# A change to a kernel

A Trainium2 kernel in raw Bass. Each change is traced through the code before it is run; then its result is given, and at the end why.

## The inputs

From the reference program:

~~~python
D_MODEL = 1024
BATCH = 1
SEQ = 256
DEPTH = 2
CONV_CH = 512
CONV_K = 3
GLA_HEADS = 4
GLA_DK = 64
GLA_DV = 128
GLA_KW = GLA_HEADS * GLA_DK
GLA_VW = GLA_HEADS * GLA_DV
GLA_RANK = 16
GLA_TAU = 16.0
GLA_CHUNK = 64
N_BRANCH = 2
IN_SIZES = (CONV_CH, CONV_CH, CONV_CH, GLA_KW, GLA_KW, GLA_VW, GLA_VW, GLA_RANK, D_MODEL, D_MODEL)
IN_COLS = 3 * CONV_CH + 2 * GLA_KW + 2 * GLA_VW + GLA_RANK + 2 * D_MODEL
D_FF = 2816
N_EXPERTS = 8
TOP_K = 2
D_FF_EXPERT = 3584
N_DENSE = (DEPTH + 1) // 2
N_MOE = DEPTH // 2
EPS = 1e-6
kernel_name = "hybrid_conv_gla_moe_block"
_drawn_inputs = setup_inputs
def setup_inputs(seed: int = 0) -> dict:
    key = jax.random.key(seed)
    ks = jax.random.split(key, 24)
    f32 = jnp.float32
    def nrm(k, shape, fan_in):
        return jax.random.normal(k, shape, f32) * (fan_in ** -0.5)
    def gain(k, shape):
        return 1.0 + 0.02 * jax.random.normal(k, shape, f32)
    return {
        "x": jax.random.normal(ks[0], (BATCH, SEQ, D_MODEL), f32),
        "ln1_g": gain(ks[1], (DEPTH, D_MODEL)),
        "w_in": nrm(ks[2], (DEPTH, D_MODEL, IN_COLS), D_MODEL),
        "w_a2": nrm(ks[3], (DEPTH, GLA_RANK, GLA_KW), GLA_RANK),
        "b_a": 0.1 * jax.random.normal(ks[4], (DEPTH, GLA_KW), f32),
        "conv_w": nrm(ks[5], (DEPTH, CONV_K, CONV_CH), CONV_K),
        "gla_norm_g": gain(ks[6], (DEPTH, GLA_DV)),
        "w_branch": nrm(ks[7], (DEPTH, N_BRANCH, CONV_CH, D_MODEL), CONV_CH),
        "w_out": nrm(ks[8], (DEPTH, D_MODEL, D_MODEL), D_MODEL),
        "ln2_g": gain(ks[9], (DEPTH, D_MODEL)),
        "ffn_w_gate": nrm(ks[10], (N_DENSE, D_MODEL, D_FF), D_MODEL),
        "ffn_w_up": nrm(ks[11], (N_DENSE, D_MODEL, D_FF), D_MODEL),
        "ffn_w_down": nrm(ks[12], (N_DENSE, D_FF, D_MODEL), D_FF),
        "w_router": nrm(ks[13], (N_MOE, D_MODEL, N_EXPERTS), D_MODEL),
        "moe_w_gate": nrm(ks[14], (N_MOE, N_EXPERTS, D_MODEL, D_FF_EXPERT), D_MODEL),
        "moe_w_up": nrm(ks[15], (N_MOE, N_EXPERTS, D_MODEL, D_FF_EXPERT), D_MODEL),
        "moe_w_down": nrm(ks[16], (N_MOE, N_EXPERTS, D_FF_EXPERT, D_MODEL), D_FF_EXPERT),
        "final_g": gain(ks[17], (D_MODEL,)),
    }
def setup_inputs(seed=0):
    import zlib
    import numpy as np
    out = dict(_drawn_inputs(seed))
    spreads = {}
    factors = {}
    for name, (base, spread) in spreads.items():
        noise = np.random.default_rng([zlib.crc32(name.encode()), seed]).standard_normal(out[name].shape)
        drawn = base * np.exp(spread * noise) if base else spread * noise
        out[name] = __import__('jax').numpy.asarray(drawn.astype(out[name].dtype))
    for name, factor in factors.items():
        out[name] = (out[name] * factor).astype(out[name].dtype)
    return out
~~~

## The kernel

This version passes the check below. Parts that the changes do not touch are left out, as marked.

~~~python
from contextlib import ExitStack
import numpy as np
import concourse.bass as bass
from concourse import mybir
F32 = mybir.dt.float32
F32R = mybir.dt.float32r
I32 = mybir.dt.int32
F16 = mybir.dt.float16
BF16 = mybir.dt.bfloat16
ALU = mybir.AluOpType
ACT = mybir.ActivationFunctionType
AX = mybir.AxisListType
P = 128
D = 1024
SEQ = 256
TB = SEQ // P
KT = D // P
DEPTH = 2
# ... lines 19 to 21 left out
HEADS = 4
DK = 64
DV = 128
KW = HEADS * DK
VW = HEADS * DV
HP = HEADS // 2
RANK = 16
TAU = 16.0
L = 64
# ... lines 31 to 38 left out
CHUNK = 2048
PIECE = CHUNK // 2
R = 6
H = 6
C_X, C_GB, C_GC = 0, CONV, 2 * CONV
C_Q = 3 * CONV
C_K = C_Q + KW
C_V = C_K + KW
# ... lines 47 to 50 left out
WIN = ([("v0", C_V), ("v1", C_V), ("q", C_Q), ("k", C_K), ("xc0", C_X), ("xc1", C_X + 256),
# ... lines 52 to 59 left out
UNIT = {name: n for n, name in enumerate(UNIT_NAMES)}
# ... lines 61 to 67 stand in the diff
ESTEPS = FFE // WIDTH
BLOCKS = WIDTH // P
PAIR = 2
DOWN = BLOCKS // PAIR
# ... lines 72 to 80 left out
SLOTS = 96
GROUPS = SLOTS // 32
# ... lines 83 to 86 left out
Y_BANK = [6, 7, 0]
SCAT_BANK = [[1, 2, 3, 4], [5, 6, 0, 7]]
QUARTERS = 4
QW = D // QUARTERS
MIX_BASE = [0, MIX_PIECES + FFN_PIECES]
FFN_BASE = MIX_PIECES
MOE_BASE = 2 * MIX_PIECES + FFN_PIECES
assert MAIN == NE * ITEM and MOE_BASE // 2 % R == RING_FIRST and PAIR * D == CHUNK
def place(i, n):
# ... lines 96 to 100 left out
    old = len(range(slot, MAIN, RING))
# ... lines 102 to 109 stand in the diff
K_SUM = K_LESS + NE * NE
K_END = K_SUM + NE
# ... lines 112 to 114 left out
def constants():
# ... lines 116 to 130 left out
    c[:, K_SUM:K_SUM + NE] = a[:, None] % 32 == e[None, :]
# ... lines 132 to 138 stand in the diff
            return ctx.enter_context(nc.sbuf_tensor(name, shape, dt))
        def sem(name):
            return ctx.enter_context(nc.semaphore(name))
        banks = ctx.enter_context(nc.psum_tensor("banks", [P, 8, 512], F32))
        bank = [banks[:, n, :] for n in range(8)]
        WORK = 16904
        mem = sb("mem", [P, R * CHUNK + WORK])
        def raw(slot, first=0, size=CHUNK):
            if isinstance(slot, int):
                return mem[:, slot * CHUNK + first:slot * CHUNK + first + size]
            return mem[:, bass.ds(slot * CHUNK + first, size)]
        w_hi = sb("w_hi", [P, H, PIECE], F32R)
        w_lo = sb("w_lo", [P, H, PIECE], F32R)
        const = sb("const", [P, K_END])
        x = sb("x", [P, TB, D])
        gain = sb("gain", [P, D])
        xt_hi = sb("xt_hi", [P, KT, SEQ], F32R)
        xt_lo = sb("xt_lo", [P, KT, SEQ], F32R)
        area = sb("area", [P, 5632], F32R)
# ... lines 158 to 165 left out
        hn_rows = nc.dram_tensor("hn_rows", (SEQ * QUARTERS, QW), F32, kind="Internal").ap()
# ... lines 167 to 172 stand in the diff
        wr_gain = sb("wr_gain", [P, KT, NE])
        tri_b, ones_b, mask_b = sb("tri_b", [P, P], BF16), sb("ones_b", [P, P], BF16), sb("mask_b", [P, TB, NE], BF16)
        own_b, own_beats = sb("own_b", [P, TB], BF16), sb("own_beats", [P, TB, NE + 1])
        def carve(at, *shape):
            n = int(np.prod(shape))
            flat = mem[:, R * CHUNK + at:R * CHUNK + at + n]
            if len(shape) == 1:
                return flat
            names = "abcd"[:len(shape)]
            spec = f"p ({' '.join(names)}) -> p {' '.join(names)}"
            return flat.rearrange(spec, **dict(zip(names, shape)))
        qT, kT = carve(0, HP, SEQ), carve(512, HP, SEQ)
# ... lines 185 to 194 left out
        sc = carve(10496, TB, HEADS, L)
# ... lines 196 to 211 stand in the diff
        wr_wide = carve(11272 + SEQ, KT, 32)
# ... lines 213 to 233 left out
        glag = sb("glag", [P, DEPTH, DV])
# ... lines 235 to 240 stand in the diff
        gates = sb("gates", [P, TB, MAX_ITEMS + 1])
# ... lines 242 to 244 left out
        ident = const[:, K_ID:K_ID + P]
        minus_half = sb("minus_half", [P, HEADS])
        first_in, half_made = [sem("first_in0"), sem("first_in1")], sem("half_made")
# ... lines 248 to 254 stand in the diff
        half_used = sem("half_used")
        hi_done, lo_done, piece_used = sem("hi_done"), sem("lo_done"), sem("piece_used")
        turned = sem("turned")
        y_full = sem("y_full")
        x_new = sem("x_new")
        sq_done, hn_done = sem("sq_done"), sem("hn_done")
        sq_own = sem("sq_own")
        sq_half, ms_done, rs_done, oms_done, ors_done = (
            sem(n) for n in ("sq_half", "ms_done", "rs_done", "oms_done", "ors_done"))
        th_done, tl_done = sem("th_done"), sem("tl_done")
        dve_step, act_step, pool_step = sem("dve_step"), sem("act_step"), sem("pool_step")
        al_done, z_full, z_read, abs_done, log_done, b_done = (sem(n) for n in (
            "al_done", "z_full", "z_read", "abs_done", "log_done", "b_done"))
        q_done, k_done, v_done, xc_done, silu_done, gate_done, gs_done = (sem(n) for n in (
            "q_done", "k_done", "v_done", "xc_done", "silu_done", "gate_done", "gs_done"))
# ... lines 270 to 280 left out
        wr_made, wide_made, lgt_full, lgt_read, lg_full, dif_done, pex_done, own_made, own_full, mask_done, rank_full, routed, init_done = (
            sem(n) for n in ("wr_made", "wide_made", "lgt_full", "lgt_read", "lg_full", "dif_done", "pex_done", "own_made", "own_full", "mask_done",
                             "rank_full", "routed", "init_done"))
# ... lines 284 to 297 left out
        def turns(ap, parts=2):
            return ap.rearrange("p (b a) -> p a b", b=parts)
        def unturned(ap, blocks=1):
            return ap.rearrange("p (m a b) -> p m b a", m=blocks, b=2)
# ... lines 302 to 306 left out
        def halves(ap):
            return ap.rearrange("p m (b a) -> p m b a", b=2)
        def later(ap, size):
            return ap.rearrange("p (n s m) -> p n s m", s=2, m=size)[:, :, 1, :]
        def unit_read(l, name):
# ... lines 312 to 315 left out
                return {"xc": xc_done, "gc": gc_done, "gb": ya_made, "go": silu_done}[kind], 2 * l + n + 1
# ... lines 317 to 323 stand in the diff
        block = ctx.enter_context(nc.Block())
        @block.sync
        def _(sp):
            def load(c, src, wait=None):
                if wait is not None:
                    sp.wait_ge(lo_done, wait)
                elif c >= R:
                    sp.wait_ge(lo_done, 2 * (c - R) + 2)
                dst = raw(c % R).rearrange("p (k n) -> p k n", k=src.shape[1])
                sp.dma_start(dst, src).then_inc(raw_in[c % R], 16)
# ... lines 334 to 353 stand in the diff
                    if l == 0 and n < 2:
# ... lines 355 to 382 left out
            def load_item(i, e, free):
# ... lines 384 to 395 left out
                for s in range(ESTEPS):
                    for n in range(DOWN):
                        f = s * WIDTH + PAIR * P * n
                        put(D_AT[s] + n, PAIR * D, of(ed_d)[f:f + PAIR * P, :].rearrange("(p c) d -> p (c d)", c=PAIR))
# ... lines 400 to 406 stand in the diff
                    sp.wait_ge(half_used, m - RING + 1)
            def free_extra(i, n):
                late = ITEM % RING
                back = late if n < late else RING
                sp.wait_ge(half_used, ITEM * i + (n - back + 1))
# ... lines 412 to 415 left out
            sp.wait_ge(routed, 1)
            n_items = sp.value_load(items[0:1, 0:1], min_val=NE, max_val=MAX_ITEMS)
            with sp.If(n_items > NE):
                with sp.Fori(NE, n_items) as i:
                    e = sp.value_load(items[0:1, bass.ds(i + 1, 1)], min_val=0, max_val=NE - 1)
# ... lines 421 to 427 stand in the diff
        def _(act):
            cur = [0]
# ... lines 430 to 446 left out
            def until(q):
                while cur[0] < min(q, MOE_BASE):
                    n = cur[0]
                    split(n)
                    cur[0] += 1
            def full(l, name):
                act.wait_ge(piece_used, MIX_BASE[l] + UNIT_PIECES[name])
                return bank[UNIT_BANK[name]]
            def norm_squares(n, parts, done=0):
                for p in parts:
                    if n == 0:
                        act.wait_ge(x_in[p // 2], 16)
                    elif n < 4:
                        act.wait_ge(x_new, 4 * (n - 1) + p + 1)
# ... lines 461 to 467 stand in the diff
                for m in parts:
                    act.wait_ge(turned, NORM_TURNED[n] + m + 1)
                    kk, t = 4 * (m % 2), m // 2
                    dst = x_t if n == 3 else xt_hi
                    nc.scalar.copy(dst[:, kk:kk + 4, t * P:(t + 1) * P],
                                   bank[4 * (n % 2) + m][:, :].rearrange("p (k t) -> p k t", k=4)).then_inc(th_done, 1)
            for l in range(DEPTH):
                base = MIX_BASE[l]
# ... lines 476 to 493 stand in the diff
                    until(base + H - 3)
# ... lines 495 to 499 left out
                    norm_transposed(2, (2, 3))
# ... lines 501 to 522 stand in the diff
                    nc.scalar.copy(halves(cv[:, 2 * n:2 * n + 2, :]), unturned(src[:, :], 2)).then_inc(xc_done, 1)
                for h in range(HP):
                    after(6 + 3 * h)
                    act.wait_ge(expo_done, HP * l + h + 1)
# ... lines 527 to 534 left out
                for n in range(8):
# ... lines 536 to 541 left out
                    src = full(l, name)
                    nc.scalar.activation(halves(gate[:, n // 4, 2 * (n % 4):2 * (n % 4) + 2, :]),
                                         unturned(src[:, :], 2), ACT.Sigmoid).then_inc(gate_done, 1)
                for t in range(TB):
                    act.wait_ge(o_full, TB * l + t + 1)
                    for h in range(HEADS):
                        ins = nc.scalar.activation(yb[:, t, h * DV:(h + 1) * DV], bank[6 + t][:, h * DV:(h + 1) * DV],
                                                   ACT.Square, accum_out=oss[:, t, h:h + 1])
# ... lines 550 to 556 stand in the diff
                    after(22 + n)
                    for m in range(2):
                        act.wait_ge(mg_made, 4 * l + 2 * n + m + 1)
                        kk = 4 * n + 2 * m
                        nc.scalar.copy(xt_hi[:, kk:kk + 2, :], gate[:, 1, kk:kk + 2, :]).then_inc(mg_h, 1)
# ... lines 562 to 664 left out
        def _(dve):
# ... lines 666 to 676 left out
            def until(q):
                while cur[0] < min(q, MOE_BASE):
                    n = cur[0]
                    split(n)
                    cur[0] += 1
            def full(l, name):
                dve.wait_ge(piece_used, MIX_BASE[l] + UNIT_PIECES[name])
                return bank[UNIT_BANK[name]]
            def first_square(n, t):
                dve.wait_ge(sq_done, 4 * n + 2 * t + 1)
                nc.vector.tensor_scalar(ms[:, t:t + 1], ss[:, 2 * t:2 * t + 1], 1.0 / D, EPS, ALU.mult, ALU.add
                                        ).then_inc(sq_half, 1)
            def mean_square(n, t):
                dve.wait_ge(sq_half, 2 * n + t + 1)
                dve.wait_ge(sq_done, 4 * n + 2 * t + 2)
                nc.vector.scalar_tensor_tensor(out=ms[:, t:t + 1], in0=ss[:, 2 * t + 1:2 * t + 2], scalar=1.0 / D,
                                               in1=ms[:, t:t + 1], op0=ALU.mult, op1=ALU.add).then_inc(ms_done, 1)
            def scaled(n, p):
# ... lines 695 to 710 stand in the diff
                kk, own_t = 4 * (m % 2), slice(m // 2 * P, (m // 2 + 1) * P)
                nc.vector.tensor_tensor(xt_lo[:, kk:kk + 4, own_t],
                                        bank[4 * (n % 2) + m][:, :].rearrange("p (k t) -> p k t", k=4),
                                        xt_hi[:, kk:kk + 4, own_t].bitcast(F32), ALU.subtract
                                        ).then_inc(tl_done, 1)
            def residual_add(p, src, n):
                t, cols = p // 2, slice(512 * (p % 2), 512 * (p % 2) + 512)
# ... lines 718 to 737 left out
# ... lines 738 to 744 stand in the diff
                bias = small[:, l, CB * TAPS:CB * TAPS + HP]
# ... lines 746 to 777 stand in the diff
                            dve.wait_ge(y_full, 2 + p)
                        else:
                            dve.wait_ge(piece_used, FFN_BASE + FFN_PIECES)
# ... lines 781 to 797 left out
                    turned_low(2, 2)
# ... lines 799 to 808 stand in the diff
                for h in range(HP):
# ... lines 810 to 812 left out
# ... lines 813 to 828 stand in the diff
                    nc.vector.tensor_copy(tri_b[:, :], const[:, K_TRI:K_TRI + P])
# ... lines 830 to 832 left out
                for n in range(2):
                    after(6 + n)
                    src = full(l, f"gc{n}")
# ... lines 836 to 950 left out
                def add_mixer(p, l=l):
# ... lines 952 to 954 left out
                    else:
                        dve.wait_ge(piece_used, MIX_BASE[l] + MIX_PIECES - 2 + 2 * half)
                    residual_add(p, bank[UNIT_BANK[f"wo{2 * half + t}"]], 2 * l + 1)
                if l == DEPTH - 1:
                    def weighed(p):
# ... lines 960 to 966 stand in the diff
                        dst = hn[:, t, :].rearrange("p (q j r) -> p q j r", q=QUARTERS, r=32)[:, :, 4 * half:4 * half + 4, :]
# ... lines 968 to 1255 left out
        def _(pool):
# ... lines 1257 to 1261 left out
            def root(n, tokens=range(TB)):
                for t in tokens:
                    pool.wait_ge(ms_done, 2 * n + t + 1)
                    nc.gpsimd.tensor_tensor(rs[:, t:t + 1], ms[:, t:t + 1], minus_half[:, 0:1], ALU.pow
                                            ).then_inc(rs_done, 1)
            nc.gpsimd.memset(minus_half[:, :], -0.5).then_inc(half_made, 1)
            nc.gpsimd.memset(ident, 0.0).then_inc(ident_cleared, 1)
            pool.wait_ge(ident_cleared, 1)
            nc.gpsimd.affine_select(out=ident, in_=ident, pattern=[[-1, P]], compare_op=ALU.not_equal, fill=1.0, base=0,
# ... lines 1271 to 1286 stand in the diff
                    for n, m in enumerate(LEVELS):
                        blk = b_h.rearrange("p (a s m) -> p a s m", s=2, m=m)
                        dst = exd[:, n, :].rearrange("p (a s m) -> p a s m", s=2, m=m)
# ... lines 1290 to 1321 left out
                for t in range(TB):
                    pool.wait_ge(oms_done, TB * l + t + 1)
# ... lines 1324 to 1330 stand in the diff
            n_items = pool.value_load(items[0:1, 0:1], min_val=NE, max_val=MAX_ITEMS)
# ... lines 1332 to 1360 left out
        def _(pe):
            def mm(out, lhs, rhs, first=False, last=False):
                return nc.tensor.matmul(out, lhs, rhs, start=first, stop=last, skip_group_check=True)
            def mm3(out, sta, mov, first=False, last=False):
                mm(out, sta[0], mov[0], first)
                mm(out, sta[0], mov[1])
                return mm(out, sta[1], mov[0], False, last)
            def piece(q, done=None):
                pe.wait_ge(lo_done, q + 1 if done is None else done)
                return w_hi[:, q % H, :], w_lo[:, q % H, :]
            def pair(p, f):
                return f(p[0]), f(p[1])
            def claim(l, name):
                n = UNIT[name]
                if n >= 4:
                    pe.wait_ge(*unit_read(l, UNIT_NAMES[n - 4]))
                else:
                    pe.wait_ge(tl_done, 8 * l + n + 1)
# ... lines 1379 to 1385 stand in the diff
                    src = x
                for k in range(4):
                    kk = 4 * j + k
# ... lines 1389 to 1395 stand in the diff
                    for k in range(4):
                        kk = 4 * half + k
                        if ready is not None and kk % 4 == 0:
                            pe.wait_ge(tl_done, ready + 3 + kk // 4)
# ... lines 1400 to 1412 stand in the diff
                for m in range(4):
# ... lines 1414 to 1416 left out
                    ins.then_inc(piece_used, 1)
            def keep_warm(count, out=bank[7]):
# ... lines 1419 to 1464 stand in the diff
# ... lines 1465 to 1472 left out
                for h in range(HP):
                    ins = nc.tensor.matmul(bank[6][:, h * SEQ:(h + 1) * SEQ], wa2[:, l, h * P:(h + 1) * P],
                                           al[0:2 * RANK, :], start=True, stop=True)
# ... lines 1476 to 1483 stand in the diff
                def scores(batch):
                    h, first = batch // 2, 4 * (batch % 2)
                    if batch == 0:
                        pe.wait_ge(v_done, 2 * l + 2)
# ... lines 1488 to 1850 left out
def kernel(**inputs):
# ... lines 1852 to 1858 left out
# ... lines 1859 to 1865 stand in the diff
# ... lines 1866 to 1872 left out
~~~

## The check

Each version is built for the chip and then run in the instruction-level simulator with its race detector on. The run must end, and the outputs must be finite and agree with the reference within bounds. A version can fail by a data race, a semaphore race, a deadlock, NaN or inf, wrong values, a read of memory that it has not written, or a refusal by the build. The simulator fills memory that was never written with NaN and refuses most reads of bytes that still belong to an earlier tile.

## Change 1, to the kernel above

~~~diff
--- before.py
+++ after.py
@@ -61,7 +61,8 @@
 UNIT_BANK = {"v0": 4, "v1": 5, **{name: n % 4 for n, name in enumerate(UNIT_NAMES)}}
 UNIT_PIECES = {**{w[0]: 2 + 2 * n for n, w in enumerate(WIN)}, "v0": 4, "go0": 24, "ya0": 42, "ya1": 42, "ya2": 44, "ya3": 44,
                "yb0": 46, "yb1": 46, "yb2": 48, "yb3": 48}
-N_TURNED = 10
+Y_TURNED = [0, 10]
+NORM_TURNED = [None, 2, 6, 12]
 STEPS = FF // 256
 FFN_PIECES = 6 * STEPS
 WIDTH = FFE // 2
@@ -102,8 +103,10 @@
     return slot, i * (16 * len(mine)) + 16 * (old - NE * len(mine) + mine.index(n) + 1)
 K_ID = 0
 K_BASE = P
-K_TRI, K_ONE, K_IOTA, K_RESET = (K_BASE + P * n for n in range(4))
-K_LVL = K_RESET + SEQ
+K_RESET = K_BASE
+K_REST = K_RESET + SEQ
+K_TRI, K_ONE, K_IOTA = (K_REST + P * n for n in range(3))
+K_LVL = K_IOTA + P
 K_REV = K_LVL + (NL + 1) * L
 K_EID = K_REV + NE
 K_LESS = K_EID + NE
@@ -132,7 +135,7 @@
     c[:, K_ROW:K_ROW + SEQ] = QUARTERS * np.arange(SEQ)[None, :] + a[:, None] // 32
     c[:, K_SLOT:K_SLOT + GROUPS] = 32 * np.arange(GROUPS)[None, :] + a[:, None] % 32 + 1
     return c
-def trunk(nc, x_d, ln1_d, w_in_d, w_al_d, w_a2_d, small_d, gla_g_d, w_br_d, w_out_d, ln2_d, fg_d, fu_d, fd_d,
+def trunk(nc, x_d, xt_d, ln1_d, w_in_d, w_al_d, w_a2_d, small_d, gla_g_d, w_br_d, w_out_d, ln2_d, fg_d, fu_d, fd_d,
           w_r_d, eg_d, eu_d, ed_d, fin_d, const_d, out_d):
     with ExitStack() as ctx:
         def sb(name, shape, dt=F32):
@@ -167,6 +170,7 @@
         y_rows = nc.dram_tensor("y_rows", (LAST * SLOTS, D), F32, kind="Internal").ap()
         key_cols = nc.dram_tensor("key_cols", (KEYS, SEQ), F16, kind="Internal").ap()
         y_out, y_back = gain[:, 0:GROUPS * QW], area[:, 4608:4608 + D].bitcast(F32)
+        x0_hi, x0_lo = (area[:, n * 2048:(n + 1) * 2048].rearrange("p (k t) -> p k t", k=KT) for n in (0, 1))
         al_both = area[:, 4096:4096 + DEPTH * KT * 2 * RANK].rearrange("p (l k r) -> p l k r", l=DEPTH, k=KT)
         zeros = sb("zeros", [P, P], F32R)
         wr_raw = sb("wr_raw", [P, KT * NE + KT])
@@ -196,16 +200,18 @@
         bb, zz, la = carve(11272, HP, SEQ), carve(11784, HP, SEQ), carve(12296, HP, SEQ)
         eb = la
         al_raw = carve(3072, DEPTH, KT, RANK)
-        one_row = carve(3072 + DEPTH * KT * RANK, P)[0:1, :]
         al = carve(10248, SEQ)
         KEPT = WORK - 4096
         assert KEPT >= max(R * CHUNK, 12808)
         hn = carve(KEPT, TB, D)
         gate = carve(KEPT, 2, KT, SEQ)
+        g_xt = carve(KEPT, KT + KT * SEQ)
+        g_cols, x_cols = g_xt[:, 0:KT], g_xt[:, KT:KT + KT * SEQ].rearrange("p (k t) -> p k t", k=KT)
         sg = carve(KEPT + 2048, 512)
         hf = carve(KEPT + 2560, 2, 512)
         rt = carve(KEPT + 3584, 512)
         square_out = [carve(KEPT + 2560, 512), carve(KEPT + 3072, 512)]
+        own_square = rt
         perm = carve(KEPT + 2048, TB, SLOTS)
         x_t = carve(9216, KT, SEQ)
         logit_rows = carve(11272, SEQ)
@@ -235,6 +241,7 @@
         ss = sb("ss", [P, 2 * TB])
         ms = sb("ms", [P, TB])
         rs = sb("rs", [P, TB])
+        rs_row = carve(5600, SEQ)
         oss = sb("oss", [P, TB, HEADS])
         ors = sb("ors", [P, TB, HEADS])
         keys = sb("keys", [P, TB, MAX_ITEMS + 1])
@@ -248,7 +255,12 @@
         params_in = sem("params_in")
         ident_cleared, ident_made, mix_in = sem("ident_cleared"), sem("ident_made"), sem("mix_in")
         x_in = [sem("x_in0"), sem("x_in1")]
-        gain_in, gain_spread = sem("gain_in"), sem("gain_spread")
+        xt_in, second_in = [sem(f"xt_in{n}") for n in range(3)], sem("second_in")
+        first_hi, first_lo = sem("first_hi"), sem("first_lo")
+        rs_full, rs_kept = sem("rs_full"), sem("rs_kept")
+        xn_made, xn_h, xn_l = sem("xn_made"), sem("xn_h"), sem("xn_l")
+        reset_in = sem("reset_in")
+        gain_in = sem("gain_in")
         al_in, al_hi, al_lo, al_full = (sem(n) for n in ("al_in", "al_hi", "al_lo", "al_full"))
         raw_in = [sem(f"raw_in{n}") for n in range(R)]
         moe_in = [sem(f"moe_in{n}") for n in range(RING)]
@@ -317,7 +329,6 @@
             if kind in ("ga", "gr"):
                 return gate_done, 8 * l + 4 * (kind == "gr") + n + 1
             return {"ya": pa_done, "yb": pb_done}[kind], 4 * l + n + 1
-        NORM_TURNED = [N_TURNED * (n // 2) + 6 * (n % 2) for n in range(4)]
         LOGIT_BANK = (3, 1)
         SUM_BANK = (3, 6)
         RANK_BANK = (5, 7)
@@ -334,20 +345,29 @@
             def rows(w, k0, nk, c0, ncol):
                 return w[k0 * P:(k0 + nk) * P, c0:c0 + ncol].rearrange("(k p) n -> p k n", p=P)
             def load_gain(n, src):
-                sp.wait_ge(hn_done, 4 * n)
+                if n > 1:
+                    sp.wait_ge(hn_done, 4 * (n - 1))
                 sp.dma_start(gain[:, :], src.partition_broadcast(P)).then_inc(gain_in, 16)
-            sp.dma_start(gain[0:1, :], ln1_d[0:1, :]).then_inc(gain_in, 16)
-            sp.dma_start(x[:, 0, :], x_d[0, 0:P, :]).then_inc(x_in[0], 16)
             def unit_rows(l, n):
                 name, col = WIN[n]
                 if name in BY_TOKEN:
                     return rows(w_in_d[l], 4 * int(name[-1]), 4, col, 512)
                 return rows(w_in_d[l], 0, KT, col, 256)
-            for part, landed in ((0, first_in[0]), (1, raw_in[0]), (2, first_in[1]), (3, raw_in[1])):
-                dst = raw(part // 2, part % 2 * PIECE, PIECE).rearrange("p (k n) -> p k n", k=2)
-                sp.dma_start(dst, rows(w_in_d[0], 2 * part, 2, C_V, 512)).then_inc(landed, 16)
-                if part == 0:
-                    sp.dma_start(x[:, 1, :], x_d[0, P:2 * P, :]).then_inc(x_in[1], 16)
+            def columns(n, first, end):
+                sp.dma_start(g_xt[:, first:end], xt_d[:, first:end]).then_inc(xt_in[n], 16)
+            def value_rows(k0, nk, landed):
+                dst = raw(k0 // 4, k0 % 4 * 512, 512 * nk).rearrange("p (k n) -> p k n", k=nk)
+                sp.dma_start(dst, rows(w_in_d[0], k0, nk, C_V, 512)).then_inc(landed, 16)
+            columns(0, 0, KT + 2 * SEQ)
+            value_rows(0, 1, first_in[0])
+            value_rows(1, 1, second_in)
+            columns(1, KT + 2 * SEQ, KT + 4 * SEQ)
+            value_rows(2, 2, raw_in[0])
+            columns(2, KT + 4 * SEQ, KT + 8 * SEQ)
+            value_rows(4, 2, first_in[1])
+            value_rows(6, 2, raw_in[1])
+            for t in range(TB):
+                sp.dma_start(x[:, t, :], x_d[0, t * P:(t + 1) * P, :]).then_inc(x_in[t], 16)
             for l in range(DEPTH):
                 c = MIX_BASE[l] // 2
                 for n in range(len(WIN)):
@@ -400,7 +420,7 @@
             def free_main(i, n):
                 m = ITEM * i + n
                 if m < WORK_SLOTS:
-                    sp.wait_ge(turned, N_TURNED + 6)
+                    sp.wait_ge(turned, Y_TURNED[1] + 2)
                 elif m < RING:
                     sp.wait_ge(lo_done, 2 * (MOE_BASE // 2 - R + m - WORK_SLOTS) + 2)
                 else:
@@ -421,7 +441,7 @@
                     load_item(i, e, lambda n: free_extra(i, n))
             for n in range(2 * TB):
                 t, cols = n // 2, slice(512 * (n % 2), 512 * (n % 2) + 512)
-                sp.wait_ge(hn_done, 4 * 4 + n + 1)
+                sp.wait_ge(hn_done, 4 * 3 + n + 1)
                 sp.dma_start(out_d[0, t * P:(t + 1) * P, cols], hn[:, t, cols]).then_inc(stored, 16)
             sp.wait_ge(stored, 16 * 2 * TB)
         @block.scalar
@@ -461,7 +481,7 @@
                     else:
                         act.wait_ge(scat_done, done + p + 1)
                     cols = slice(512 * (p % 2), 512 * (p % 2) + 512)
-                    junk = square_out[p % 2] if n == 3 else hn[:, p // 2, cols]
+                    junk = square_out[p % 2] if n in (0, 3) else hn[:, p // 2, cols]
                     nc.scalar.activation(junk, x[:, p // 2, cols], ACT.Square,
                                          accum_out=ss[:, p:p + 1]).then_inc(sq_done, 1)
             def norm_transposed(n, parts):
@@ -476,18 +496,32 @@
                 def after(chunk, base=base):
                     until(base + 2 * chunk + 2 + H)
                 if l == 0:
-                    norm_squares(0, (0,))
-                    until(1)
-                    norm_squares(0, (2, 3))
-                    norm_transposed(0, (0,))
+                    def weighed_high(m):
+                        if m < 3:
+                            act.wait_ge(xt_in[m], 16)
+                        for kk in (2 * m, 2 * m + 1):
+                            ins = nc.scalar.mul(x0_hi[:, kk, :], x_cols[:, kk, :], g_cols[:, kk:kk + 1])
+                        ins.then_inc(th_done, 1)
+                    def normed_high(half):
+                        kk = 4 * half
+                        act.wait_ge(xn_made, half + 1)
+                        nc.scalar.copy(xt_hi[:, kk:kk + 4, :], x_cols[:, kk:kk + 4, :]).then_inc(xn_h, 1)
+                    weighed_high(0)
+                    act.wait_ge(first_in[0], 16)
+                    nc.scalar.copy(w_hi[:, 0, 0:512], raw(0, 0, 512)).then_inc(first_hi, 1)
+                    act.wait_ge(second_in, 16)
+                    nc.scalar.copy(w_hi[:, 0, 512:1024], raw(0, 512, 512)).then_inc(hi_done, 1)
+                    cur[0] = 1
+                    weighed_high(1)
                     until(2)
-                    norm_transposed(0, (1,))
-                    until(3)
-                    norm_transposed(0, (2,))
+                    weighed_high(2)
+                    weighed_high(3)
                     until(4)
-                    norm_transposed(0, (3,))
                     act.wait_ge(al_in, 16)
                     nc.scalar.copy(al_both[:, :, :, 0:RANK], al_raw).then_inc(al_hi, 1)
+                    norm_squares(0, (0, 2))
+                    until(H + 1)
+                    normed_high(0)
                     until(H + 2)
                 else:
                     norm_squares(2, (0, 1))
@@ -501,22 +535,29 @@
                     until(base + H)
                 def value(t, l=l):
                     src = full(l, f"v{t}")
+                    if l == 0:
+                        act.wait_ge(rs_done, t + 1)
+                        nc.scalar.mul(halves(v[:, t:t + 1, :]), unturned(src[:, :]), rs[:, t:t + 1]).then_inc(v_done, 1)
+                        return
                     nc.scalar.copy(halves(v[:, t:t + 1, :]), unturned(src[:, :])).then_inc(v_done, 1)
                 act.wait_ge(abs_done, l + 1)
                 step(nc.scalar.activation(la[:, :, :], la[:, :, :], ACT.Exp, scale=-1.0))
                 nc.scalar.activation(la[:, :, :], la[:, :, :], ACT.Ln, bias=1.0).then_inc(log_done, 1)
+                if l == 0:
+                    normed_high(1)
                 after(0)
                 value(0)
                 after(1)
                 value(1)
                 act.wait_ge(b_done, l + 1)
                 nc.scalar.activation(eb[:, :, :], bb[:, :, :], ACT.Exp, scale=1.0 / TAU).then_inc(eb_done, 1)
-                after(2)
-                src = full(l, "q")
-                nc.scalar.mul(halves(qT[:, :, :]), unturned(src[:, :], HP), DK ** -0.5).then_inc(q_done, 1)
-                after(3)
-                src = full(l, "k")
-                nc.scalar.copy(halves(kT[:, :, :]), unturned(src[:, :], HP)).then_inc(k_done, 1)
+                if l:
+                    after(2)
+                    src = full(l, "q")
+                    nc.scalar.mul(halves(qT[:, :, :]), unturned(src[:, :], HP), DK ** -0.5).then_inc(q_done, 1)
+                    after(3)
+                    src = full(l, "k")
+                    nc.scalar.copy(halves(kT[:, :, :]), unturned(src[:, :], HP)).then_inc(k_done, 1)
                 for n in range(2):
                     after(4 + n)
                     src = full(l, f"xc{n}")
@@ -550,7 +591,7 @@
                     ins.then_inc(o_sq, 1)
                 after(20)
                 for n in range(2):
-                    act.wait_ge(turned, N_TURNED * l + 4 + n + 1)
+                    act.wait_ge(turned, Y_TURNED[l] + n + 1)
                     nc.scalar.copy(yb_hi[:, 2 * n:2 * n + 2, :],
                                    bank[4 + n][:, :].rearrange("p (b t) -> p b t", b=2)).then_inc(yt_h, 1)
                 for n in range(2):
@@ -695,16 +736,10 @@
                 t, cols = p // 2, slice(512 * (p % 2), 512 * (p % 2) + 512)
                 if p % 2 == 0:
                     dve.wait_ge(rs_done, 2 * n + t + 1)
-                if n == 0:
-                    if p < 2:
-                        dve.wait_ge(gain_spread, p + 1)
-                    g = bank[6 + p % 2][:, :]
-                else:
-                    if p == 0:
-                        dve.wait_ge(gain_in, 16 * (n + 1))
-                    g = gain[:, cols]
+                if p == 0:
+                    dve.wait_ge(gain_in, 16 * n)
                 nc.vector.scalar_tensor_tensor(out=hn[:, t, cols], in0=x[:, t, cols], scalar=rs[:, t:t + 1],
-                                               in1=g, op0=ALU.mult, op1=ALU.mult
+                                               in1=gain[:, cols], op0=ALU.mult, op1=ALU.mult
                                                ).then_inc(hn_done, 1)
             def turned_low(n, m):
                 dve.wait_ge(th_done, 4 * n + m + 1)
@@ -738,7 +773,6 @@
             nc.vector.memset(zeros[:, :].bitcast(F32), 0.0).then_inc(init_done, 1)
             nc.vector.memset(keys[:, :, :], 0.0)
             nc.vector.memset(gates[:, :, :], 0.0)
-            nc.vector.memset(one_row, 1.0).then_inc(init_done, 1)
             for l in range(DEPTH):
                 base = MIX_BASE[l]
                 taps = small[:, l, 0:CB * TAPS].rearrange("p (b j) -> p b j", b=CB)
@@ -746,32 +780,54 @@
                 def after(chunk, base=base):
                     until(base + 2 * chunk + 2 + H)
                 if l == 0:
-                    dve.wait_ge(x_in[0], 16)
-                    nc.vector.scalar_tensor_tensor(out=hn[:, 0, 512:1024], in0=x[:, 0, 512:1024], scalar=1.0,
-                                                   in1=x[:, 0, 512:1024], op0=ALU.mult, op1=ALU.mult,
-                                                   accum_out=ss[:, 1:2]).then_inc(sq_own, 1)
-                    first_square(0, 0)
-                    dve.wait_ge(sq_own, 1)
-                    dve.sem_inc(sq_done, 1)
-                    mean_square(0, 0)
-                    scaled(0, 0)
-                    scaled(0, 1)
-                    until(1)
-                    first_square(0, 1)
-                    mean_square(0, 1)
-                    turned_low(0, 0)
-                    scaled(0, 2)
+                    def weighed_low(m):
+                        dve.wait_ge(th_done, m + 1)
+                        for kk in (2 * m, 2 * m + 1):
+                            ins = nc.vector.scalar_tensor_tensor(out=x0_lo[:, kk, :], in0=x_cols[:, kk, :],
+                                                                 scalar=g_cols[:, kk:kk + 1], in1=x0_hi[:, kk, :].bitcast(F32),
+                                                                 op0=ALU.mult, op1=ALU.subtract)
+                        ins.then_inc(tl_done, 1)
+                    def own_half(t):
+                        dve.wait_ge(x_in[t], 16)
+                        nc.vector.scalar_tensor_tensor(out=own_square, in0=x[:, t, 512:1024], scalar=1.0,
+                                                       in1=x[:, t, 512:1024], op0=ALU.mult, op1=ALU.mult,
+                                                       accum_out=ss[:, 2 * t + 1:2 * t + 2]).then_inc(sq_own, 1)
+                        first_square(0, t)
+                        dve.wait_ge(sq_own, t + 1)
+                        dve.sem_inc(sq_done, 1)
+                        mean_square(0, t)
+                    def normed(half):
+                        for kk in range(4 * half, 4 * half + 4):
+                            ins = nc.vector.scalar_tensor_tensor(out=x_cols[:, kk, :], in0=x_cols[:, kk, :],
+                                                                 scalar=g_cols[:, kk:kk + 1], in1=rs_row[:, :],
+                                                                 op0=ALU.mult, op1=ALU.mult)
+                        ins.then_inc(xn_made, 1)
+                    def normed_low(half):
+                        kk = 4 * half
+                        dve.wait_ge(xn_h, half + 1)
+                        nc.vector.tensor_tensor(xt_lo[:, kk:kk + 4, :], x_cols[:, kk:kk + 4, :],
+                                                xt_hi[:, kk:kk + 4, :].bitcast(F32), ALU.subtract).then_inc(xn_l, 1)
+                    weighed_low(0)
+                    dve.wait_ge(first_hi, 1)
+                    nc.vector.tensor_tensor(w_lo[:, 0, 0:512], raw(0, 0, 512), w_hi[:, 0, 0:512].bitcast(F32),
+                                            ALU.subtract).then_inc(first_lo, 1)
+                    dve.wait_ge(hi_done, 1)
+                    nc.vector.tensor_tensor(w_lo[:, 0, 512:1024], raw(0, 512, 512), w_hi[:, 0, 512:1024].bitcast(F32),
+                                            ALU.subtract).then_inc(lo_done, 1)
+                    cur[0] = 1
+                    weighed_low(1)
                     until(2)
-                    turned_low(0, 2)
-                    turned_low(0, 1)
-                    until(3)
-                    scaled(0, 3)
+                    weighed_low(2)
+                    weighed_low(3)
                     until(4)
-                    turned_low(0, 3)
+                    own_half(0)
                     dve.wait_ge(al_hi, 1)
                     nc.vector.tensor_tensor(al_both[:, :, :, RANK:2 * RANK], al_raw, al_both[:, :, :, 0:RANK].bitcast(F32),
                                             ALU.subtract).then_inc(al_lo, 1)
+                    own_half(1)
                     until(H)
+                    dve.wait_ge(rs_full, 1)
+                    nc.vector.tensor_copy(rs_row[:, :], bank[7][:, 0:SEQ]).then_inc(rs_kept, 1)
                 else:
                     def add_ffn(p):
                         if p < 3:
@@ -799,10 +855,16 @@
                     turned_low(2, 3)
                     until(base + H)
                 dve.wait_ge(al_full, l + 1)
-                nc.vector.tensor_copy(al[0:2 * RANK, :].rearrange("p (b a) -> p b a", b=2),
-                                      unturned(bank[UNIT_BANK["alow"]][0:2 * RANK, 0:SEQ])[:, 0, :, :]).then_inc(al_done, 1)
+                al_turned = unturned(bank[UNIT_BANK["alow"]][0:2 * RANK, 0:SEQ])[:, 0, :, :]
+                own_al = al[0:2 * RANK, :].rearrange("p (b a) -> p b a", b=2)
                 if l == 0:
+                    dve.wait_ge(rs_kept, 1)
+                    nc.vector.tensor_tensor(own_al, al_turned, rs_row[0:2 * RANK, :].rearrange("p (b a) -> p b a", b=2),
+                                            ALU.mult).then_inc(al_done, 1)
+                    normed(0)
                     until(H + 1)
+                else:
+                    nc.vector.tensor_copy(own_al, al_turned).then_inc(al_done, 1)
                 dve.wait_ge(z_full, l + 1)
                 if l == 0:
                     dve.wait_ge(mix_in, 48)
@@ -813,16 +875,30 @@
                 dve.wait_ge(z_read, l + 1)
                 nc.vector.scalar_tensor_tensor(out=la[:, :, :], in0=zz[:, :, :], scalar=-1.0, in1=zz[:, :, :],
                                                op0=ALU.mult, op1=ALU.max).then_inc(abs_done, 1)
+                if l == 0:
+                    normed(1)
                 dve.wait_ge(log_done, l + 1)
                 step(nc.vector.scalar_tensor_tensor(out=zz[:, :, :], in0=zz[:, :, :], scalar=0.0, in1=la[:, :, :],
                                                     op0=ALU.min, op1=ALU.subtract))
                 if l == 0:
-                    dve.wait_ge(params_in, 48)
+                    dve.wait_ge(reset_in, 16)
                 for h in range(HP):
                     ins = nc.vector.tensor_tensor_scan(bb[:, h, :], const[:, K_RESET:K_RESET + SEQ], zz[:, h, :],
                                                        0.0, ALU.mult, ALU.add)
                 ins.then_inc(b_done, 1)
                 if l == 0:
+                    normed_low(0)
+                    rs_both = rs_row[:, :].rearrange("p (b a) -> p b a", b=2).unsqueeze(1).to_broadcast([P, HP, 2, SEQ // 2])
+                    after(1)
+                    src = full(l, "q")
+                    nc.vector.scalar_tensor_tensor(out=halves(qT[:, :, :]), in0=unturned(src[:, :], HP), scalar=DK ** -0.5,
+                                                   in1=rs_both, op0=ALU.mult, op1=ALU.mult).then_inc(q_done, 1)
+                    normed_low(1)
+                    after(2)
+                    src = full(l, "k")
+                    nc.vector.tensor_tensor(halves(kT[:, :, :]), unturned(src[:, :], HP), rs_both, ALU.mult).then_inc(k_done, 1)
+                    after(3)
+                    dve.wait_ge(params_in, 48)
                     gain_of = wr_raw[:, KT * NE:KT * NE + KT]
                     nc.vector.tensor_tensor(wr_gain[:, :, :], wr_raw[:, 0:KT * NE].rearrange("p (k e) -> p k e", k=KT),
                                             gain_of.unsqueeze(2).to_broadcast([P, KT, NE]), ALU.mult).then_inc(wr_made, 1)
@@ -960,7 +1036,7 @@
                         t, half = p // 2, p % 2
                         dve.wait_ge(x_new, 4 * 2 + p + 1)
                         if p == 0:
-                            dve.wait_ge(gain_in, 64)
+                            dve.wait_ge(gain_in, 48)
                         def quarters(ap):
                             return ap.rearrange("p (j q r) -> p q j r", q=QUARTERS, r=32)
                         cols = slice(512 * half, 512 * half + 512)
@@ -1271,16 +1347,20 @@
                                     channel_multiplier=1).then_inc(ident_made, 1)
             pool.wait_ge(half_made, 1)
             for l in range(DEPTH):
-                root(2 * l)
                 if l == 0:
+                    pool.wait_ge(raw_in[0], 16)
                     nc.gpsimd.dma_start(al_raw.rearrange("p l k r -> p (l k r)"), w_al_d[:, :]).then_inc(al_in, 16)
                     nc.gpsimd.dma_start(small.rearrange("p l n -> p (l n)"), small_d[:, :]).then_inc(mix_in, 16)
                     for part in range(2):
                         nc.gpsimd.dma_start(wa2[part * RANK:(part + 1) * RANK, :, :], w_a2_d.rearrange("l r n -> r l n")
                                             ).then_inc(mix_in, 16)
-                    nc.gpsimd.dma_start(const[:, K_BASE:K_END], const_d[:, K_BASE:K_END]).then_inc(params_in, 16)
+                    nc.gpsimd.dma_start(const[:, K_RESET:K_REST], const_d[:, K_RESET:K_REST]).then_inc(reset_in, 16)
+                    root(0)
+                    nc.gpsimd.dma_start(const[:, K_REST:K_END], const_d[:, K_REST:K_END]).then_inc(params_in, 16)
                     nc.gpsimd.dma_start(glag[:, :, :], gla_g_d.partition_broadcast(P)).then_inc(params_in, 16)
                     nc.gpsimd.dma_start(wr_raw[:, :], w_r_d[:, :]).then_inc(params_in, 16)
+                else:
+                    root(2 * l)
                 for h in range(HP):
                     pool.wait_ge(b_done, l + 1)
                     b_h = bb[:, h, :]
@@ -1324,7 +1404,7 @@
                     nc.gpsimd.tensor_tensor(ors[:, t, :], oss[:, t, :], minus_half[:, :], ALU.pow
                                             ).then_inc(ors_done, 1)
                 root(2 * l + 1)
-            pool.wait_ge(hn_done, 4 * 4)
+            pool.wait_ge(hn_done, 4 * 3)
             nc.gpsimd.dma_start(hn_rows.rearrange("(t p q) n -> p t (q n)", p=P, q=QUARTERS), hn[:, :, :]
                                 ).then_inc(hn_out, 16)
             pool.wait_ge(routed, 1)
@@ -1379,7 +1459,7 @@
                 return bank[n % 4]
             def transposes(n, t, j):
                 if n < 3:
-                    pe.wait_ge(hn_done, 4 * n + 2 * t + j + 1)
+                    pe.wait_ge(hn_done, 4 * (n - 1) + 2 * t + j + 1)
                     src = hn
                 else:
                     pe.wait_ge(x_new, 4 * 2 + 2 * t + j + 1)
@@ -1389,7 +1469,7 @@
                     ins = nc.tensor.transpose(bank[4 * (n % 2) + 2 * t + j][:, k * P:(k + 1) * P],
                                               src[:, t, kk * P:(kk + 1) * P], ident)
                 ins.then_inc(turned, 1)
-            def channels(out, q0, blocks=2, counts=(None, None), ready=None):
+            def channels(out, q0, blocks=2, counts=(None, None), ready=None, of=(xt_hi, xt_lo)):
                 for half in range(2):
                     w = piece(q0 + half, counts[half])
                     w = pair(w, lambda a: a.rearrange("p (k n) -> p k n", k=4))
@@ -1400,13 +1480,13 @@
                         for b in range(blocks):
                             ins = mm3(out[:, b * SEQ:(b + 1) * SEQ],
                                       pair(w, lambda a: a[:, k, b * P:(b + 1) * P]),
-                                      (turns(xt_hi[:, kk, :]), turns(xt_lo[:, kk, :])),
+                                      (turns(of[0][:, kk, :]), turns(of[1][:, kk, :])),
                                       kk == 0 and b == 0, kk == KT - 1 and b == blocks - 1)
                     ins.then_inc(piece_used, 1)
-            def token_products(out, t, w, m, first, last):
-                for k in range(2):
+            def token_products(out, t, w, m, first, last, of=(xt_hi, xt_lo), ks=range(2)):
+                for k in ks:
                     kk = 2 * m + k
-                    ins = mm3(out, (xt_hi[:, kk, t * P:(t + 1) * P], xt_lo[:, kk, t * P:(t + 1) * P]),
+                    ins = mm3(out, (of[0][:, kk, t * P:(t + 1) * P], of[1][:, kk, t * P:(t + 1) * P]),
                               pair(w, lambda a: turns(a[:, 512 * k:512 * k + 512])), first and k == 0, last and k == 1)
                 return ins
             def tokens(outs, q0):
@@ -1419,46 +1499,51 @@
                 for _ in range(count):
                     mm(out[:, :], zeros[:, :], zeros[:, 0:1].to_broadcast([P, 512]), True, True)
             def value_pass(q0, m, t, ready):
-                pe.wait_ge(tl_done, ready + 2 * t + m // 2 + 1 if ready else 2 * (m // 2) + t + 1)
+                pe.wait_ge(tl_done, ready + 2 * t + m // 2 + 1)
                 ins = token_products(bank[4 + t][:, :], t, piece(q0 + m), m, m == 0, m == 3)
                 if t == TB - 1:
                     ins.then_inc(piece_used, 1)
-            def low_rank(out, l):
+            def first_value_pass(m, t):
+                pe.wait_ge(tl_done, m + 1)
+                ins = token_products(bank[4 + t][:, :], t, piece(m), m, False, m == 3, (x0_hi, x0_lo))
+                if t == TB - 1:
+                    ins.then_inc(piece_used, 1)
+            def first_piece():
+                pe.wait_ge(tl_done, 1)
+                w = w_hi[:, 0, :], w_lo[:, 0, :]
+                for k, landed in ((0, first_lo), (1, lo_done)):
+                    pe.wait_ge(landed, 1)
+                    for t in range(TB):
+                        ins = token_products(bank[4 + t][:, :], t, w, 0, k == 0, False, (x0_hi, x0_lo), (k,))
+                ins.then_inc(piece_used, 1)
+            def low_rank(out, l, of=(xt_hi, xt_lo)):
                 pe.wait_ge(al_lo, 1)
                 pe.wait_ge(tl_done, 8 * l + 4)
                 for kk in range(KT):
-                    for xt in (xt_hi, xt_lo):
+                    for xt in of:
                         ins = mm(out[0:2 * RANK, 0:SEQ], al_both[:, l, kk, :], turns(xt[:, kk, :]),
-                                 kk == 0 and xt is xt_hi, kk == KT - 1 and xt is xt_lo)
+                                 kk == 0 and xt is of[0], kk == KT - 1 and xt is of[1])
                 ins.then_inc(al_full, 1)
             pe.wait_ge(init_done, 1)
-            keep_warm(3)
-            pe.wait_ge(init_done, 2)
-            pe.wait_ge(gain_in, 16)
-            for h in range(2):
-                ins = nc.tensor.matmul(bank[6 + h][:, :], one_row, gain[0:1, 512 * h:512 * h + 512], start=True, stop=True)
-                ins.then_inc(gain_spread, 1)
-            keep_warm(2, bank[3])
-            pe.wait_ge(ident_made, 1)
+            keep_warm(11)
             for l in range(DEPTH):
                 base = MIX_BASE[l]
                 if l == 0:
-                    transposes(0, 0, 0)
-                transposes(2 * l, 0, 1)
-                if l == 0:
-                    keep_warm(3, bank[3])
-                value_pass(base, 0, 0, 8 * l)
-                if l == 0:
-                    transposes(0, 1, 0)
-                    value_pass(base, 1, 0, 0)
-                    value_pass(base, 0, 1, 0)
-                    value_pass(base, 1, 1, 0)
-                    transposes(0, 1, 1)
-                    value_pass(base, 2, 0, 0)
-                    value_pass(base, 3, 0, 0)
-                    low_rank(claim(l, "alow"), l)
-                    value_pass(base, 2, 1, 0)
+                    first_piece()
+                    for m in (1, 2):
+                        for t in range(TB):
+                            first_value_pass(m, t)
+                    first_value_pass(3, 0)
+                    low_rank(claim(l, "alow"), l, (x0_hi, x0_lo))
+                    pe.wait_ge(ident_made, 1)
+                    for t in range(TB):
+                        pe.wait_ge(rs_done, t + 1)
+                        ins = mm(bank[7][:, t * P:(t + 1) * P], rs[:, t:t + 1].to_broadcast([P, P]), ident, True, True)
+                    ins.then_inc(rs_full, 1)
+                    first_value_pass(3, 1)
                 else:
+                    transposes(2 * l, 0, 1)
+                    value_pass(base, 0, 0, 8 * l)
                     value_pass(base, 1, 0, 8 * l)
                     value_pass(base, 2, 0, 8 * l)
                     transposes(2 * l, 1, 0)
@@ -1476,8 +1561,13 @@
                 ins.then_inc(z_full, 1)
                 if l:
                     value_pass(base, 2, 1, 8 * l)
-                value_pass(base, 3, 1, 8 * l)
+                    value_pass(base, 3, 1, 8 * l)
                 def win(n, base=base, l=l):
+                    if l == 0 and n < 4:
+                        channels(claim(l, WIN[n][0]), base + 2 * n, of=(x0_hi, x0_lo))
+                        return
+                    if l == 0 and n == 4:
+                        pe.wait_ge(xn_l, 2)
                     channels(claim(l, WIN[n][0]), base + 2 * n)
                 for n in range(2, 10):
                     win(n)
@@ -1859,7 +1949,9 @@
     w_al = a["w_in"][:, :, C_AL:C_AL + RANK].reshape(DEPTH, KT, P, RANK).transpose(2, 0, 1, 3).reshape(P, -1)
     w_router = a["w_router"][0].reshape(KT, P, NE).transpose(1, 0, 2).reshape(P, -1)
     w_router = np.ascontiguousarray(np.concatenate([w_router, a["ln2_g"][DEPTH - 1].reshape(KT, P).T], axis=1))
-    feed = [("x", a["x"]), ("ln1", a["ln1_g"]), ("w_in", a["w_in"]), ("w_al", np.ascontiguousarray(w_al)), ("w_a2", a["w_a2"]),
+    x_cols = a["x"][0].T.reshape(KT, P, SEQ).transpose(1, 0, 2).reshape(P, -1)
+    x_cols = np.ascontiguousarray(np.concatenate([a["ln1_g"][0].reshape(KT, P).T, x_cols], axis=1))
+    feed = [("x", a["x"]), ("xt", x_cols), ("ln1", a["ln1_g"]), ("w_in", a["w_in"]), ("w_al", np.ascontiguousarray(w_al)), ("w_a2", a["w_a2"]),
             ("small", np.ascontiguousarray(small.transpose(1, 0, 2).reshape(P, -1))), ("gla_g", a["gla_norm_g"]),
             ("w_br", a["w_branch"]), ("w_out", a["w_out"]), ("ln2", a["ln2_g"]), ("fg", a["ffn_w_gate"]),
             ("fu", a["ffn_w_up"]), ("fd", a["ffn_w_down"]), ("w_r", w_router), ("eg", a["moe_w_gate"]),
~~~

### Trace

1. Hunks in order.
- Constants: `Y_TURNED`, `NORM_TURNED`; `K_RESET` moves to 128, `K_REST` = 384.
- `xt_d`, `x0_hi`/`x0_lo` in `area`, `g_xt` and `own_square` in the kept region, `rs_row` at carve 5600, twelve new semaphores. `one_row` and `gain_spread` go.
- SP: x columns, piece 0 in two halves, x rows later; `hn_done` thresholds drop by 4, `gain_in` by 16.
- ACT: `weighed_high`, hand-split piece 0, `normed_high`, v scaled by `rs`, q/k moved off ACT in layer 0.
- DVE: `weighed_low`, `own_half`, `normed`, `rs_row`, scaled al, q and k.
- Pool: `reset_in` DMA apart, `root(0)` after the first DMAs.
- PE: no norm-0 transposes, `first_piece`, `first_value_pass`, `rs` broadcast into bank 7, `of=`. Host: `x_cols`.

2. Layout. WORK = 16904, KEPT = 12808. `g_xt` takes 8 + 2048 = 2056 words, 12808 to 14864. `square_out` is 15368 to 16392, `own_square` = `rt` is 16392 to 16904. These are disjoint. `x0_hi` is area 0:2048, `x0_lo` 2048:4096, `al_both` 4096:4608. No SBUF tensor is added, so space does not grow.

3. Host order: `a["x"][0].T.reshape(KT, P, SEQ).transpose(1, 0, 2)` gives p, k, t for channel k*128+p, the order of `rows`. Gain columns match. DMA splits end at 520, 1032, 2056, so kk 0-1, 2-3, 4-7. `weighed_high(m)` waits `xt_in[m]` for m < 3, and m = 3 reads kk 6, 7 from `xt_in[2]`. Covered.

4. Weights: `value_rows(0,1)` fills raw(0, 0, 512), `(1,1)` raw(0, 512, 512), `(2,2)` the second half of slot 0, `(4,2)` and `(6,2)` slot 1. Piece 0: ACT raises `first_hi`, then `hi_done` to 1; DVE raises `first_lo`, then `lo_done` to 1; both set `cur[0] = 1`. PE k=0 waits `first_lo`, k=1 `lo_done`. Start is set only at k=0 in banks 4 and 5. `piece_used` becomes 1, then 2, 3, 4 with t=1 of each m, matching `UNIT_PIECES` v0 = v1 = 4.

5. Does dropping four `turned` break a count? Layer 0 y: 1-2 (`Y_TURNED[0]` = 0). Norm 1: 3-6 (2). Norm 2: 7-10 (6). Layer 1 y: 11-12 (10). Norm 3: 13-16 (12). `free_main` waits 12, the same event as the old 16. Counts agree.

6. `hn_done`: norm 1 gives 1-4, norm 2 5-8, norm 3 9-12, final 13-16. Transposes wait 4*(n-1)+2t+j+1; Pool waits 12; the stores 13-16. Gain loads: norm 1 waits 16, norm 2 32, `weighed` 48. `load_gain(1)` without a wait overwrites nothing read earlier, since the `ln1` row is gone. `th_done` and `tl_done` still count 4 for norm 0.

7. `sq_done` now: ACT p0, p2; DVE two `sem_inc`. Can ACT p2 pass for DVE's own half? `first_square(0,0)` needs 1, which only ACT p0 can give first. DVE then waits `sq_own` 1 before its inc, so at `mean_square(0,0)` two are already in. `first_square(0,1)` needs 3, which forces p2; 4 follows DVE's second inc after `sq_own` 2. Every read has its writer finished.

8. Bank 7: lhsT = `rs` broadcast, rhs = `ident`, so out[m, n] = rs[n]. PE waits `rs_done` and `ident_made`. The two starts use disjoint columns and nothing accumulates across them. `rs_full` sits on the last matmul; TensorE matmuls complete in program order, as the Trainium skill's TensorE page states. DVE copies, and waits `rs_kept` before reading `rs_row`, which closes the same-engine read-after-write. `keep_warm` used bank 7 earlier on PE itself.

9. Algebra: alow, q, k and v come from x*g. al is multiplied by `rs_row` viewed b, a, matching `unturned` of column 2a+b for token 128b+a. q gets DK**-0.5 and rs, k gets rs. v rows are tokens, scaled by the per-partition `rs[:, t:t+1]`. All four are normalised once. The q operands have three free dims, with a single PSUM input, so the VectorE one-PSUM-input rule holds.

10. `x_cols` rewritten in place by `normed`: ACT's earlier reads are ordered by `th_done`. `normed_high` waits `xn_made`; `normed_low` waits `xn_h`; PE waits `xn_l` 2 before win(4), the first to read `xt_hi`. `gate` overlays `x_cols`, but its first write needs a later unit from PE, hence after `xn_l` 2. Closed.

11. Deadlock? ACT: al_hi, squares, until(7) (piece 6 wants `piece_used` 1), `normed_high(0)`. DVE: `own_half(0)`, al_lo, `own_half(1)`, until(6), `rs_full`. PE: `low_rank` needs `al_lo`, then `rs_done` from Pool's `root(0)`, queued behind DMAs whose only wait is `raw_in[0]`. No cycle. ACT Ln precedes `normed_high(1)`; DVE `normed(1)` precedes its `log_done` wait. Good.

12. Middle trip: DVE until(10) needs `hi_done` 10, given by ACT `after(1)` with `piece_used` 4. q needs 6: win(2), `lo_done` 6. `normed_low(1)` precedes until(12). k needs 8: win(3), `lo_done` 8. ACT in `after(4)` needs `piece_used` up to 10 from win(4), which needs `xn_l` 2, raised before DVE's until(12). It moves on.

13. Does `b_done` no longer implying `params_in` leave a reader uncovered? The scan reads only `K_RESET`, under `reset_in`. DVE waits `params_in` 48 (three DMAs) before `wr_raw` and `tri_b`. Pool's printed exd lines read `b_h`; other constant readers are left out.

14. Does Pool's `exd`, or another carve, overlay `rs_row` (5600-5856) or `area` 0:4096 while they live? The offsets in lines 185-194 and 158-165 are left out. ACT's `expo_done` stage comes after until(20), thus `piece_used` 14, past the last `x0` read at 8. Pool after `b_done` is one early writer, and no printed line puts it there.

15. Forecast: counts, ordering and algebra close. The riskiest new access is the late `rs_row` and `x0` reading beside Pool's work; the in-place `x_cols` is closed by `dve.wait_ge(xn_h, half + 1)` and `pe.wait_ge(xn_l, 2)`. A pass is expected, with the unseen carves as the remaining risk.

Verdict before the run: it passes the check (chance of passing: 76 in 100).

### Result

The version was refused by the build.

~~~text
AssertionError: scalar_tensor_tensor: in0 lowers to [[4096, 128], [256, 2], [1, 2], [2, 128]], which has 3 free dimensions of more than one element; the compiler back end takes at most two besides the partition dimension (contiguous dimensions merge: slice or rearrange the operand so that they do, or issue one scalar_tensor_tensor per outer index) (the compiler back end: "ScalarTensorTensor instruction requires 2D or 3D inputs")
  line 1962, in kernel: trunk(nc, *args)
  line 705, in trunk: @block.vector
  line 894, in _: nc.vector.scalar_tensor_tensor(out=halves(qT[:, :, :]), in0=unturned(src[:, :], HP), scalar=DK ** -0.5,
~~~

## Trying a fix

The message refuses `in0` of the new layer 0 q `scalar_tensor_tensor`: more than two free dimensions besides the partition. `unturned(src[:, :], HP)` views the 512 columns as `m b a`: two blocks of step 256, two of step 1, 128 of step 2. Step 1 does not merge with step 2 in that order, so three remain, the printed [256, 2], [1, 2], [2, 128]. Step 9 noted three free dims but weighed only the PSUM input. The fault came with moving q from ACT to this DVE line. The repair here keeps the permutation and gives each instruction one block: one head pair leaves [1, 2], [2, 128]. The k `tensor_tensor` has the same operand. The message does not judge it, but the build stopped earlier, so it is split likewise. Each increment stays on the last instruction of its pair.

~~~diff
--- before.py
+++ after.py
@@ -889,13 +889,19 @@
                 if l == 0:
                     normed_low(0)
-                    rs_both = rs_row[:, :].rearrange("p (b a) -> p b a", b=2).unsqueeze(1).to_broadcast([P, HP, 2, SEQ // 2])
+                    rs_halves = rs_row[:, :].rearrange("p (b a) -> p b a", b=2).unsqueeze(1)
                     after(1)
                     src = full(l, "q")
-                    nc.vector.scalar_tensor_tensor(out=halves(qT[:, :, :]), in0=unturned(src[:, :], HP), scalar=DK ** -0.5,
-                                                   in1=rs_both, op0=ALU.mult, op1=ALU.mult).then_inc(q_done, 1)
+                    for h in range(HP):
+                        ins = nc.vector.scalar_tensor_tensor(out=halves(qT[:, h:h + 1, :]),
+                                                             in0=unturned(src[:, h * SEQ:(h + 1) * SEQ]), scalar=DK ** -0.5,
+                                                             in1=rs_halves, op0=ALU.mult, op1=ALU.mult)
+                    ins.then_inc(q_done, 1)
                     normed_low(1)
                     after(2)
                     src = full(l, "k")
-                    nc.vector.tensor_tensor(halves(kT[:, :, :]), unturned(src[:, :], HP), rs_both, ALU.mult).then_inc(k_done, 1)
+                    for h in range(HP):
+                        ins = nc.vector.tensor_tensor(halves(kT[:, h:h + 1, :]), unturned(src[:, h * SEQ:(h + 1) * SEQ]),
+                                                      rs_halves, ALU.mult)
+                    ins.then_inc(k_done, 1)
                     after(3)
                     dve.wait_ge(params_in, 48)
~~~

Each q and k operand now has shape [P, 1, 2, 128] and at most two free dimensions larger than one. The two instructions of a pair cover disjoint halves of `qT` or `kT`, and `q_done` and `k_done` still rise once, on the last in DVE order. No space is added. The main risk is a fault that the refusal hid: the version has never run, so the many new semaphores, `sq_done` with two incrementing engines and the left-out carves are untested. Chance of passing: 66 in 100.

The patched version failed with a data race.

~~~text
RaceCondition: Single-core race (core 0)
WRITE(mem) without proper synchronization with prior op WRITE(mem) which is Activation instruction #15, but this WRITE is only synchronized with Activation instructions through #0.
Prior Instruction I-1330 : ACT Activation wait:S[x_in0]>=16 out=[dt.float32@mem_set+27656:[[29192, 128], [1, 512]], dt.float32@ss_set:[[4, 128], [1, 1]]] in=[dt.float32@x_set:[[2048, 128], [1, 512]], 0, 1, 0] func=ActivationFunctionType.Square  update:S[sq_done]++1
Current Instruction I-1332 : ACT Activation wait:S[x_in1]>=16 out=[dt.float32@mem_set+27656:[[29192, 128], [1, 512]], dt.float32@ss_set+2:[[4, 128], [1, 1]]] in=[dt.float32@x_set+1024:[[2048, 128], [1, 512]], 0, 1, 0] func=ActivationFunctionType.Square  update:S[sq_done]++1
~~~

### A second try, on top of the first

The first fault is gone: the build accepted the split q and k products. A fault that the refusal hid now shows, on another engine. I-1330 and I-1332 are ACT's squares of p = 0 and p = 2. Both write `mem` at +27656, which is R * CHUNK = 12288 plus 15368, the start of `square_out[0]`. The change set `junk = square_out[p % 2]` for norm 0 and calls `norm_squares(0, (0, 2))`, and both parts are even. The second square waits only for `x_in1`, so nothing covers the first write. The repair tried here orders p = 2 after p = 0. A wait for `ms_done` 1 does so: `mean_square(0, 0)` follows `sq_done` of p = 0. Two buffers would also clear the overlap, but the wait additionally places the increment of p = 2 after DVE's wait for `sq_done` 2, which also counts DVE's own increment.

~~~diff
--- before.py
+++ after.py
@@ -520,5 +520,7 @@
                     act.wait_ge(al_in, 16)
                     nc.scalar.copy(al_both[:, :, :, 0:RANK], al_raw).then_inc(al_hi, 1)
-                    norm_squares(0, (0, 2))
+                    norm_squares(0, (0,))
+                    act.wait_ge(ms_done, 1)
+                    norm_squares(0, (2,))
                     until(H + 1)
                     normed_high(0)
~~~

ACT's p = 2 write now follows p = 0 through `sq_done`, DVE and `ms_done`. No cycle arises: `own_half(0)` needs only p = 0 and pieces that ACT has already split, and DVE's `al_hi` wait is met before the squares. The `sq_done` total stays 4. `own_square` is already ordered by `sq_own`. What remains is the risk of a further race behind this one, above all where `rs_row` or `x0_hi` and `x0_lo` meet left-out carves. Chance of passing: 66 in 100.

The patched version passed the check.

The runs confirm both cures for the check; the patched version was not run on a chip. The `ms_done` wait adds more order than the data need: nothing printed reads the junk squares, and separate buffers would end the overlap of writes. By the printed lines separate buffers alone would leave the increment of p = 2 ordered neither after DVE's wait for `sq_done` 2 nor after DVE's own increment, which that wait counts. It gives up ACT's p = 2 square, and the pieces after it, beside DVE's `own_half(0)`. The `kT` split was not tested alone.

## Why change 1 failed

The deciding rule comes from the build's message: `scalar_tensor_tensor` takes at most two free dimensions besides the partition after contiguous ones merge. Free-dimension neighbours of nonzero step, as in `in0`, merge when the outer step equals inner step times inner count. Before the change, ScalarE's `nc.scalar.mul` took this view.

The race detector wants a completion wait or an explicit drain between two ScalarE instructions' writes of the same bytes, even though both are on one engine. Before the change the norm 0 squares went to separate parts of `hn`, so no two of them shared bytes.

On a chip. The build refuses this version, so no program exists and nothing reaches a chip.

The trace in hindsight. Step 9 went wrong. It wrote "The q operands have three free dims, with a single PSUM input, so the VectorE one-PSUM-input rule holds." The count was right for `in0`, the operand that the message names, but it was set against a rule about memory. That VectorE's `scalar_tensor_tensor` accepts the shape ScalarE's `mul` had accepted was assumed.

The printed code gave the warning. The diff takes the layer 0 view from one instruction and gives it to another. The new alow product beside it drops the block dimension with `[:, 0, :, :]`, leaving two free dimensions.

Steps 2 and 7 also skipped one place. Step 2 compared the junk buffers with each other and with the x columns, but not two uses of one buffer. Step 7 followed the count of `sq_done` through p0 and p2 without asking where each square writes its output, so step 15's "counts, ordering and algebra close" was wrong about ordering. The first run past the build showed that pair as a race, and the patched version, which orders it, passed.

To carry over. When an operation with a permuted view moves from ScalarE to a VectorE `scalar_tensor_tensor`, lower each operand to step and count pairs, merge what is contiguous, and compare the remaining free dimensions with that instruction's limit of two. When the parts that an engine handles, or the scratch buffers that they use, change, recompute which buffer each part writes and what orders two writes to one buffer.
